# A change to a kernel

A Trainium2 kernel in raw Bass. Each change is traced through the code before it is run; then its result is given, and at the end why.

## The inputs

From the reference program:

~~~python
D_MODEL = 1024
BATCH = 1
SEQ = 1024
DEPTH = 1
DEC_BATCH = 8
DEC_SEQ = 8
PAST_LEN = 8192
PAGE_SIZE = 128
RW_HEAD = 64
RW_HEADS = D_MODEL // 128
RW_DIM = RW_HEADS * RW_HEAD
RW_DECAY_LORA = 64
RW_A_LORA = 64
RW_GATE_LORA = 128
RW_LN_EPS = 64e-5
RW_COLS = 3 * RW_DIM + RW_DECAY_LORA + RW_A_LORA + RW_GATE_LORA
SSM_DIM = D_MODEL
SSM_HEAD = 64
SSM_HEADS = SSM_DIM // SSM_HEAD
SSM_GROUPS = 2
SSM_STATE = 128
SSM_CONV = 4
SSM_CHUNK = 128
SSM_CONV_DIM = SSM_DIM + 2 * SSM_GROUPS * SSM_STATE
SSM_COLS = SSM_DIM + SSM_CONV_DIM + SSM_HEADS
GATE_COLS = 2 * D_MODEL
IN_COLS = RW_COLS + SSM_COLS + GATE_COLS
PEER_HEADS = 8
PEER_NKEYS = 128
PEER_EXPERTS = PEER_NKEYS * PEER_NKEYS
PEER_TOPK = 16
PEER_DKEY = 256
PEER_BLOCK = 128
NORM_EPS = 1e-6
kernel_name = 'rwkv7_mamba2_peer_hybrid_step'
~~~

The reference program's inputs, by name, type and shape:

~~~text
x_prompt: float32 [1, 1024, 1024]
x_sample: float32 [8, 8, 1024]
c_prompt: float32 [1, 1024]
c_sample: float32 [8, 1024]
state_shift: float32 [1, 8, 1024]
state_wkv: float32 [1, 8, 8, 64, 64]
state_conv: float32 [1, 8, 3, 1536]
state_ssm: float32 [1, 8, 16, 64, 128]
w_ada: float32 [1, 1024, 6144]
b_ada: float32 [1, 6144]
norm1_g: float32 [1, 1024]
w_in: float32 [1, 1024, 6416]
rw_mu: float32 [1, 1792]
rw_w0: float32 [1, 512]
rw_w2: float32 [1, 64, 512]
rw_a0: float32 [1, 512]
rw_a2: float32 [1, 64, 512]
rw_g2: float32 [1, 128, 512]
rw_k_k: float32 [1, 512]
rw_k_a: float32 [1, 512]
rw_r_k: float32 [1, 8, 64]
rw_ln_w: float32 [1, 512]
rw_ln_b: float32 [1, 512]
ssm_conv_w: float32 [1, 4, 1536]
ssm_conv_b: float32 [1, 1536]
ssm_dt_bias: float32 [1, 16]
ssm_A_log: float32 [1, 16]
ssm_D: float32 [1, 16]
ssm_norm_w: float32 [1, 1024]
w_pa: float32 [1, 512, 1024]
w_pb: float32 [1, 1024, 1024]
w_out: float32 [1, 1024, 1024]
norm2_g: float32 [1, 1024]
peer_wq: float32 [1, 1024, 2048]
peer_keys: float32 [1, 8, 2, 128, 128]
peer_u: float32 [1, 16384, 1024]
peer_v: float32 [1, 16384, 1024]
final_g: float32 [1024]
w_ada_f: float32 [1024, 2048]
b_ada_f: float32 [2048]
~~~

## The kernel

This version passes the check below. Parts that the changes do not touch are left out, as marked.

~~~python
from contextlib import ExitStack
import numpy as np
import concourse.bass as bass
from concourse import mybir
F32 = mybir.dt.float32
F32R = mybir.dt.float32r
I32 = mybir.dt.int32
U32 = mybir.dt.uint32
ALU = mybir.AluOpType
ACT = mybir.ActivationFunctionType
AX = mybir.AxisListType
P = 128
D = 1024
KC = D // P
# ... lines 15 to 32 left out
NCH = SEQ // CL
# ... lines 34 to 36 left out
PH, NK, TOPK = 8, 128, 16
# ... lines 38 to 49 left out
ROW = 4 * P + D
ROW_V = 2 * P
ROW_RUNS = ((0, ROW_V + D), (P, ROW_V + D), (ROW_V, ROW_V + D + P), (ROW_V, ROW))
# ... lines 53 to 62 left out
        self.sem, self.steps, self.n, self.lead = sem, list(steps), len(steps), lead
        assert len(set(steps)) == len(steps), steps
        self.next = 0
    def inc(self, step):
        assert self.steps[self.next % self.n] == step, (self.steps[self.next % self.n], step)
        self.next += 1
        return self.sem, 1
# ... lines 70 to 73 left out
    def now(self, step, r):
        return r * self.n + (self.n * self.lead + self.steps.index(step) + 1)
# ... lines 76 to 81 left out
def col_tile(q, rows=COL_TILE):
# ... lines 83 to 91 left out
        self.nc, self.ctx, self.io, self.sems, self.old = nc, ctx, io, [], []
# ... lines 93 to 101 left out
    def twin(self, name, shape, at=None):
# ... lines 103 to 109 left out
def scale_gain(k, at, g, tiles=slice(0, 8)):
    n, gains = tiles.stop - tiles.start, k.par[:, PCOLS[g]][:, tiles]
    part = k.mod[:, at + tiles.start:at + tiles.stop, :]
    return k.nc.vector.scalar_tensor_tensor(out=part, in0=part, scalar=1.0, in1=bc(gains.unsqueeze(2), [P, n, NCOND]),
                                            op0=ALU.add, op1=ALU.mult)
def phase_start(k, pj, low_at):
    nc, io = k.nc, k.io
    NSMP = NSEQ * DSEQ
    xh, xl = pj.xh, pj.xl
    with ExitStack() as ctx:
# ... lines 120 to 165 left out
        with nc.Block() as block:
# ... lines 167 to 263 left out
            def _(pe):
                def group(g):
                    pe.wait_ge(s_w[g % 2], 16 * (g // 2 + 1))
                    if g >= 2:
                        pe.wait_ge(s_row, g - 1)
                    for j in range(0, KC, COL_TILES):
                        for q in range(COL_TILES):
                            mm = nc.tensor.matmul(ps[g % 2][col_tile(q), :], k.cT[:, j + q, :], w[g % 2][:, j + q, :],
                                                  start=j == 0, stop=j == KC - COL_TILES)
                    mm.then_inc(s_mm, 1)
                def turn(g):
                    pe.wait_ge(s_row, g + 1)
                    if g >= 2:
                        pe.wait_ge(s_mod, g - 1)
                    for m in range(4):
                        mm = nc.tensor.matmul(pst[g % 2][:, m * NCOND:(m + 1) * NCOND], row[g % 2][:, m * P:(m + 1) * P],
                                              k.fold[:, 0:NCOND], start=True, stop=True)
                    mm.then_inc(s_turn, 1)
# ... lines 282 to 387 left out
def token_shift(dve, out, ext, mu, sub_done, wait_sub):
    for o, e in zip(out, ext):
        for ov, (prev, cur) in zip(token_views(o), predecessor_views(e)):
            last = dve.tensor_tensor(ov, prev, cur, ALU.subtract)
    last.then_inc(*sub_done)
    wait_sub()
    for o, e, m in zip(out, ext, mu):
        for ov, (_, cur) in zip(token_views(o), predecessor_views(e)):
            last = dve.scalar_tensor_tensor(out=ov, in0=ov, scalar=m, in1=cur, op0=ALU.mult, op1=ALU.add)
# ... lines 397 to 409 left out
        self.whole, self.size, self.at = whole, size, 0
# ... lines 411 to 419 left out
class Projection:
# ... lines 421 to 435 left out
        self.s_st = [k.sem(f"in_stored{i}") for i in range(2)]
# ... lines 437 to 439 left out
    def stored(self, eng, t):
# ... lines 441 to 482 left out
        io = self.k.io
# ... lines 484 to 508 left out
def phase_inputs(k, pj):
    nc, io = k.nc, k.io
    with ExitStack() as ctx:
# ... lines 512 to 524 left out
        rows = c_.take(SH, 3, T)
# ... lines 526 to 529 left out
        linv, lprev, cs, kk, rn, t1, kp, gate = (r_.take(P, T) for n in range(8))
# ... lines 531 to 552 left out
        s_st = k.sem("rwp_stored")
# ... lines 554 to 564 left out
        with nc.Block() as block:
# ... lines 566 to 642 left out
                            pe.wait_ge(AC.sem, AC.now("gate", r))
# ... lines 644 to 658 left out
            def _(act):
# ... lines 660 to 722 left out
                def turn(r, last):
# ... lines 724 to 730 left out
                    act.wait_ge(PE.sem, PE.now("gate", r))
# ... lines 732 to 751 left out
                    act.wait_ge(AC.sem, AC.now("gate", r))
# ... lines 753 to 944 left out
    for p_, rows in heads:
# ... lines 946 to 951 left out
    for p_, rows in heads:
# ... lines 953 to 957 left out
        for p_, rows in heads:
# ... lines 959 to 967 left out
        for p_, rows in heads:
# ... lines 969 to 972 left out
        for p_, rows in heads:
# ... lines 974 to 1017 left out
        part = lambda ap: ap[:, :, needed]
# ... lines 1019 to 1041 left out
        after = lambda *steps: [f"{s}_0" for s in steps]
# ... lines 1043 to 1056 left out
        io = self.k.io
# ... lines 1058 to 1064 left out
        self.rows = [right(f"rows{i}", [SH, 3, SL]) for i in range(2)]
# ... lines 1066 to 1073 left out
        rows = self.k.io["ssd_rows"]
# ... lines 1075 to 1078 left out
        for q, part in enumerate(halves()):
            eng.dma_start(self.d[part, :], bc(self.k.io["ssm_D"][q:q + 1, :], [64, KC])).then_inc(self.k.s_d, 16)
def phase_rw_prompt(k, rws, ssd):
    nc, io = k.nc, k.io
    BANK_Y, BANK_S, BANK_MOD = 0, 1, 2
    with ExitStack() as ctx:
# ... lines 1085 to 1110 left out
        R = NCH // 2
# ... lines 1112 to 1126 left out
        with nc.Block() as block:
# ... lines 1128 to 1337 left out
            def _(dve):
# ... lines 1339 to 1373 left out
                def sample_state_part():
# ... lines 1375 to 1387 left out
                    def add(p_):
                        dve.wait_ge(s_pair, p_ + 1)
                        v.tensor_tensor(St[:, :, p_, :], b.ps[:, SBANK[p_], :].rearrange("p (s t) -> p s t", s=NSEQ),
                                        St[:, :, p_, :], ALU.add).then_inc(s_pair_add, 1)
                    def scale(p_):
# ... lines 1393 to 1408 left out
def phase_ssd_prompt(k, ssd, smp, ob, d, z, S, s_out):
    nc, io = k.nc, k.io
    with ExitStack() as ctx:
        sb = lambda n, s: ctx.enter_context(nc.sbuf_tensor(f"sp_{n}", s, F32))
        two = lambda n, s: [sb(f"{n}{i}", s) for i in range(2)]
        inx, rows, csb, s_x, s_in = ssd.inx, ssd.rows, ssd.csb, ssd.s_x, ssd.s_in
# ... lines 1415 to 1435 left out
        with nc.Block() as block:
# ... lines 1437 to 1523 left out
            def _(dve):
                v = nc.vector
                def front(c):
# ... lines 1527 to 1538 left out
                    for g in range(SG):
                        hh = slice(8 * g, 8 * g + 8)
                        last = v.tensor_tensor(ce[h][:, hh, :], ce[h][:, hh, :], bc(inx[c % 3][:, 10 + g:11 + g, :], [P, 8, SL]), ALU.mult)
                    last.then_inc(*DF.inc("ce"))
                    dve.wait_ge(AF.sem, AF.done("dec", c))
                    for g in range(SG):
                        hh = slice(8 * g, 8 * g + 8)
                        last = v.tensor_tensor(w[h][:, hh, :], w[h][:, hh, :], bc(cb[h][:, g:g + 1, :], [P, 8, SL]), ALU.mult)
                    last.then_inc(*DF.inc("w"))
                def back(c):
                    h = c % 2
                    dve.wait_ge(PB.sem, PB.done("y", c))
                    for i in range(KC):
                        last = v.scalar_tensor_tensor(out=ob[:, i, tok(c)], in0=inx[c % 3][:, i, :], scalar=d[:, i:i + 1], in1=yv[:, i, :],
# ... lines 1553 to 1556 left out
                    for g in range(SG):
                        sv = S[:, 8 * g:8 * g + 8, :]
                        last = v.tensor_tensor(sv, sv, ps[:, 6 + g, :].rearrange("p (h m) -> p h m", h=8), ALU.add)
# ... lines 1560 to 1570 left out
        (_, zp), (_, zs) = predecessor_views(k.io["proj"][Z0 + i])
# ... lines 1572 to 1579 left out
        self.inx, self.rows = k.lasting("ss_in", [P, NXBC, L]), k.lasting("ss_rows", [SH, 3, L])
# ... lines 1581 to 1584 left out
        io = self.k.io
# ... lines 1586 to 1602 left out
def phase_ssd_samples_and_post(k, smp, oa, ob, d, z, mw, s_prompt):
    nc, io = k.nc, k.io
    L = NSEQ * DSEQ
    GT = KC // SG
    GH = SH // SG
# ... lines 1608 to 1614 left out
    with ExitStack() as ctx:
        sb = lambda n, s: ctx.enter_context(nc.sbuf_tensor(f"ss_{n}", s, F32))
        inx, rows, csb = smp.inx, smp.rows, smp.csb
        gate, bonus = ([sb(f"{n}{i}", [P, T]) for i in range(2)] for n in ("gate", "bonus"))
# ... lines 1619 to 1682 left out
        with nc.Block() as block:
            @block.sync
            def _(sp):
# ... lines 1686 to 1688 left out
                def load_gates(p_):
                    h = p_ % 2
                    if p_ >= 2:
                        sp.wait_ge(s_gate, p_ - 1)
                    sp.dma_start(gate[h][:, :], io["rw_gate"][p_]).then_inc(k.s_rw_in[h], 16)
                    sp.dma_start(bonus[h][:, :], io["rw_bonus"][p_]).then_inc(k.s_rw_in[h], 16)
# ... lines 1695 to 1735 left out
            def _(pe):
# ... lines 1737 to 1785 left out
                def heads(lo, hi):
                    for pair in range(lo // 2, hi // 2):
                        group = halves()[2 * pair // GH]
# ... lines 1789 to 1949 left out
            def _(dve):
# ... lines 1951 to 1969 left out
                def scale(g, tiles=range(GT)):
# ... lines 1971 to 2037 left out
def phase_merge(k, oa, ob, x1, xa, rounded, rstd, mw):
    nc, io = k.nc, k.io
    oa_r, ob_r, x1_r, xa_r = rounded
    as_f = lambda ap: ap.bitcast(F32)
    with ExitStack() as ctx:
        sb = lambda n, s, dt=F32: ctx.enter_context(nc.sbuf_tensor(f"mg_{n}", s, dt))
        def both(n, s):
            return sb(n, s), k.twin(f"mg_{n}_rounded", s)
# ... lines 2046 to 2090 left out
        with nc.Block() as block:
# ... lines 2092 to 2205 left out
            def _(act):
                copy = lambda out, in_: nc.scalar.activation(out, in_, ACT.Copy)
# ... lines 2208 to 2216 left out
                def gates(m):
# ... lines 2218 to 2254 left out
            def _(dve):
# ... lines 2256 to 2285 left out
                def scale(m):
# ... lines 2287 to 2305 left out
    (xp, xs), (yp, ys), (_, ts) = token_views(x), token_views(y), token_views(tmp)
# ... lines 2307 to 2312 left out
GTILES = 4
TG = GTILES * P
TD = T - TG
# ... lines 2316 to 2318 left out
def phase_scores(k, early, x1, rstd, xg, xd, val, idx):
    nc, io = k.nc, k.io
    NQ = 2 * PH
    with ExitStack() as ctx:
# ... lines 2323 to 2349 left out
        with nc.Block() as block:
# ... lines 2351 to 2380 left out
            def _(pe):
# ... lines 2382 to 2419 left out
                for g in range(SCORE_GROUPS):
                    if g >= 2:
                        pe.wait_ge(early.GE.sem, early.GE.now("all", g - 2))
                    early.group(pe, g, g)
            @block.scalar
            def _(act):
                def scores(i):
# ... lines 2427 to 2432 left out
                    nc.scalar.activation(sc[i % 2][0:LAST, NTILE - 1, :], flat_s[0:LAST, full:full + NK], ACT.Copy).then_inc(s_se, 1)
                def split(i):
# ... lines 2435 to 2437 left out
                    nc.scalar.activation(wh[part_of(i)][:, :, :], w[i % 2][:, :, :], ACT.Copy).then_inc(s_wh, 1)
                def high(kc):
# ... lines 2440 to 2445 left out
                    nc.scalar.activation(x[0][:, kc, to], x1[:, kc, of], ACT.Copy).then_inc(*NH.inc(name))
                early.credit(act, None, None)
                def evac(i):
# ... lines 2449 to 2453 left out
                    nc.scalar.activation(q[i % 2][:, TG + half:T], out[:, 2, 0:half], ACT.Copy).then_inc(s_qe, 1)
# ... lines 2455 to 2543 left out
NPAIRS = NK // 2
TB = 64
NTB = TD // TB
BATCH = 4
WEIGHT_PIECES = 4
SPREAD_GROUPS = 6
# ... lines 2550 to 2559 left out
class EarlyGroups:
# ... lines 2561 to 2563 left out
    def __init__(self, k, count):
        self.k, self.count = k, count
        self.s_u = [k.sem(f"eg_u{i}_loaded") for i in range(2)]
        self.s_st = [k.sem(f"eg_act{i}_stored") for i in range(2)]
        self.PU = Progress(k.sem("eg_u_products"), "all")
        self.GE = Progress(k.sem("eg_gelu"), "all", lead=self.RING)
        self.UH = Progress(k.sem("eg_u_high"), "all")
        self.UL = Progress(k.sem("eg_u_low"), "all")
# ... lines 2572 to 2596 left out
    def load(self, sp, g, par):
        if isinstance(g, int):
            g %= self.count
        sp.dma_start(self.u[par % 2][:, :, :], self.k.io["u"][g]).then_inc(self.s_u[par % 2], 16)
    def load_next(self, sp, g, par):
        if self.exists(g + 2):
            sp.wait_ge(self.UL.sem, self.UL.now("all", g))
            self.load(sp, g + 2, par)
    def store(self, sp, g, par):
        sp.wait_ge(self.GE.sem, self.GE.now("all", g))
        row = self.k.io["expert_rows"][g]
        sp.dma_start(row[:, 0:ROW_V], self.out[par % 2][:, 0:ROW_V]).then_inc(self.s_st[par % 2], 16)
        sp.dma_start(row[:, ROW_V + D:ROW], self.out[par % 2][:, ROW_V:TG]).then_inc(self.s_st[par % 2], 16)
    def all_stored(self, sp):
        for i in range(2):
            sp.wait_ge(self.s_st[i], 32 * (self.count // 2) + 32)
    def credit(self, act, pe, pool):
        if act:
            self.GE.credit(act)
            self.UH.credit(act)
            for i in range(2):
                act.sem_inc(self.s_st[i], 32)
# ... lines 2619 to 2622 left out
    def pair(self, par, number):
        return self.RING // 2 * number + par // 2
    def high(self, act, g, par, number):
        if self.exists(g):
            act.wait_ge(self.s_u[par % 2], 16 * self.pair(par, number) + 16)
            self.k.nc.scalar.activation(self.uh[self.part(g, par)][:, :, :], self.u[par % 2][:, :, :], ACT.Copy).then_inc(*self.UH.inc("all"))
    def low(self, pool, g, par):
        if self.exists(g):
            pool.wait_ge(self.UH.sem, self.UH.now("all", g))
            at = self.part(g, par)
            self.k.nc.gpsimd.tensor_tensor(self.ul[at][:, :, :], self.u[par % 2][:, :, :], self.uh[at][:, :, :].bitcast(F32),
                                           ALU.subtract).then_inc(*self.UL.inc("all"))
    def products(self, pe, g, par):
        pe.wait_ge(self.UL.sem, self.UL.now("all", g))
        pe.wait_ge(self.GE.sem, self.GE.earlier("all", self.depth, g))
        at = self.part(g, par)
# ... lines 2639 to 2641 left out
        last.then_inc(*self.PU.inc("all"))
    def group(self, pe, g, par):
        for _ in self.products(pe, g, par):
            pass
    def gelu(self, act, g, par, number):
        act.wait_ge(self.PU.sem, self.PU.now("all", g))
        act.wait_ge(self.s_st[par % 2], 32 * self.pair(par, number) + 32)
        self.k.nc.scalar.activation(self.out[par % 2][:, :], self.ps[par][:, :], ACT.Gelu).then_inc(*self.GE.inc("all"))
# ... lines 2650 to 2652 left out
def phase_topk(k, early, val, idx, selT, where, gates):
# ... lines 2654 to 2656 left out
    with ExitStack() as ctx:
# ... lines 2658 to 2679 left out
        DG = Progress(k.sem("tk_dve_gathered"), *common, "flat", "where", "sum", "rec", "gate")
        DD = Progress(k.sem("tk_dve_dense"), *common, "sum", "rec", "gate")
        early.banks(ctx, "tke")
        def select(v, j, jj, slot, n, DV, done, done_before):
# ... lines 2684 to 2724 left out
            for side in range(2):
# ... lines 2726 to 2728 left out
                for h in range(PH):
                    e_ = eq[r, TOPK * h:TOPK * h + TOPK, :]
                    last = v.tensor_tensor(e_, e_, bc(idh[:, h, side, :].unsqueeze(1), [n, TOPK, TOPK]), ALU.mult)
# ... lines 2732 to 2747 left out
            gate = out[r, 2, :] if dense else gates[:, bass.ds(jj, 1), :].rearrange("p a k -> p (a k)")
            v.tensor_tensor(gate.rearrange("p (h a) -> p h a", h=PH), prob[r, :, :],
                            bc(ssum[r, :].unsqueeze(2), [n, PH, TOPK]), ALU.mult).then_inc(*DV.inc("gate"))
# ... lines 2751 to 2764 left out
        with nc.Block() as block:
# ... lines 2766 to 2787 left out
            def _(act):
# ... lines 2789 to 2792 left out
                def body(j, jj, slot, n, DV, groups):
# ... lines 2794 to 2800 left out
                    if DV is DD:
# ... lines 2802 to 2804 left out
                        nc.scalar.activation(dst, ps[slot][:, 0:3 * P].rearrange("p (q t) -> p q t", q=3)[:, :, 0:n],
                                             ACT.Copy).then_inc(*AC.inc("sel"))
                tiles(act, body)
            @block.tensor
            def _(pe):
                PE.credit(pe)
                def body(j, jj, slot, n, DV, groups):
                    for g, par, _ in groups:
                        early.group(pe, g, par)
                    if DV is DD:
                        pe.wait_ge(DV.sem, DV.now("gate", jj))
# ... lines 2816 to 2821 left out
            def _(dve):
# ... lines 2823 to 2828 left out
                def body(j, jj, slot, n, DV, groups):
                    def done(S_, step):
                        dve.wait_ge(S_.sem, S_.now(step, j if S_ is EX else jj))
# ... lines 2832 to 2839 left out
def phase_spread(k, early, selT):
    nc, io = k.nc, k.io
    AHEAD = 2
    RING = AHEAD * BATCH
    NB = TB // BATCH
    BANKS = 2
    SG_ = SPREAD_GROUPS
    FILL = SG_ * 3 * KC // NB
    NHOT = NTB * NB
    PIECES = WEIGHT_PIECES
    HALF = BATCH // 2
    LOW, HIGH = 2, 3
    with ExitStack() as ctx:
# ... lines 2853 to 2862 left out
        EACH, ERING = 2 * SG_, early.RING
# ... lines 2864 to 2867 left out
        s_st = k.s_weights_stored = [k.sem(f"wt_stored{i}") for i in range(2)]
        batches = [f"batch{n}" for n in range(NB)]
        hots = [f"hot{n}" for n in range(NB)]
        CP = Progress(k.sem("wt_high_copied"), *batches)
        OH = Progress(k.sem("wt_onehots"), *[s for pair in zip(hots, batches) for s in pair])
        GA = Progress(k.sem("wt_gated"), *batches)
        PE = Progress(k.sem("wt_matmul"), *batches)
        EV = Progress(k.sem("wt_evac"), *batches)
        def blocks(eng, body):
            with eng.Fori(0, NTB // 2) as r:
                for h in range(2):
                    body(2 * r + h, h, r)
            body(NTB - 1, 0, NTB // 2)
        def in_line(body):
            for b in range(NTB):
                body(b, b % 2, b // 2)
        def group(r, h, i):
            g = TOPK_EARLY + SG_ * h + i
            return EACH * r + g, g % ERING, EACH // ERING * r + g // ERING
# ... lines 2887 to 2890 left out
        with nc.Block() as block:
            @block.gpsimd
            def _(pool):
# ... lines 2894 to 2897 left out
                def body(b, slot, r):
                    for i in range(SG_):
                        g, par, _ = group(r, slot, i)
                        early.low(pool, g + ERING, par)
                blocks(pool, body)
            @block.sync
            def _(sp):
                def store_piece(b, slot, i):
# ... lines 2906 to 2933 stand in the diff
                OH.credit(dve)
                def split(n, lo, hi):
                    dve.wait_ge(s_high, n)
                    w = selT[:, LOW, lo:hi]
# ... lines 2938 to 2945 left out
                def add_low(m):
                    b, n = divmod(m, NB)
                    dve.wait_ge(CP.sem, CP.now(batches[n], b))
                    out = stage[b % 2][:, :, n * BATCH:(n + 1) * BATCH]
                    v.tensor_tensor(out, out, ps[:, m % BANKS, :, 0, :].rearrange("p t f -> p f t"),
                                    ALU.add).then_inc(*EV.inc(batches[n]))
# ... lines 2952 to 2956 left out
                for m in range(NHOT):
# ... lines 2958 to 2969 left out
                    onehots(one2[:, at:at + BATCH, :], 1, col, col + BATCH).then_inc(*OH.inc(batches[n]))
# ... lines 2971 to 2973 left out
            def _(pe):
                PE.credit(pe)
                def body(b, slot, r):
                    u_steps = (step for i in range(SG_) for step in early.products(pe, *group(r, slot, i)[:2]))
                    for n in range(NB):
                        if b == 0:
                            for _ in range(FILL):
                                next(u_steps)
                        pe.wait_ge(OH.sem, OH.now(batches[n], b))
                        pe.wait_ge(GA.sem, GA.now(batches[n], b))
                        pe.wait_ge(EV.sem, EV.back(n, BANKS, b))
# ... lines 2985 to 2987 left out
                        mm.then_inc(*PE.inc(batches[n]))
# ... lines 2989 to 2995 left out
            def _(act):
# ... lines 2997 to 2999 left out
                for i in range(2):
                    act.sem_inc(s_st[i], 16)
                FINISHED = {-(-3 * KC * (i + 1) // FILL) - 1: i for i in range(SG_)}
                def rounded(lo, hi):
                    nc.scalar.activation(selT[:, HIGH, lo:hi].bitcast(F32R), selT[:, LOW, lo:hi], ACT.Copy).then_inc(s_high, 1)
                def gate(m):
# ... lines 3006 to 3011 left out
                    last.then_inc(*GA.inc(batches[n]))
                def copy_high(b, slot, r, n):
                    if n == 0:
                        act.wait_ge(s_st[slot], 16 * PIECES * r + 16)
                    act.wait_ge(PE.sem, PE.now(batches[n], b))
                    nc.scalar.activation(stage[slot][:, :, n * BATCH:(n + 1) * BATCH],
                                         ps[:, n % BANKS, :, 1, :].rearrange("p t f -> p f t"),
                                         ACT.Copy).then_inc(*CP.inc(batches[n]))
# ... lines 3020 to 3032 left out
SLOTS = 2
NSLOT = SLOTS * GTILES
def phase_experts_and_final(k, first, x, where, gates, acc, acc_tok):
    nc, io = k.nc, k.io
    with ExitStack() as ctx:
# ... lines 3038 to 3048 left out
        rows = [sb(f"rows{i}", [P, length[i % GTILES]]) for i in range(NSLOT)]
        rows_end = nc.sbuf_base
        here = [sb(f"here{i}", [P, GTILES, SLOTS], U32) for i in range(2)]
        gate = [sb(f"gate{i}", [P, GTILES, SLOTS]) for i in range(2)]
        wsp = sb("wsp", [P, NSLOT])
        psa = [ctx.enter_context(nc.psum_tensor(f"ex_psa{i}", [P, 512], F32)) for i in range(2)]
        pso = [ctx.enter_context(nc.psum_tensor(f"ex_pso{i}", [P, 2, 512], F32)) for i in range(3)]
        s_u = [k.sem(f"ex_u{s}_loaded") for s in range(2)]
        s_v = k.s_v_first
        s_g = [k.sem(f"ex_g{s}_loaded") for s in range(2)]
        s_here = k.sem("ex_here_staged")
        s_row = [k.sem(f"ex_rows{i}_loaded") for i in range(NSLOT)]
        s_zero = k.sem("ex_acc_zeroed")
        jobs = [f"u{s}{c}" for s in range(2) for c in range(2)]
        outs = [f"d{n}" for n in range(KC)]
        PU = Progress(k.sem("ex_u_products"), *jobs)
        PV = Progress(k.sem("ex_v_products"), *outs)
        GE = Progress(k.sem("ex_gelu"), *jobs)
# ... lines 3067 to 3074 left out
        GS = Progress(k.sem("ex_slot_gates"), "all")
        WS = Progress(k.sem("ex_slot_weights"), *[f"x{i}" for i in range(NSLOT)])
        SX = Progress(k.sem("ex_slot_added"), *[f"x{i}" for i in range(NSLOT)], lead=2)
# ... lines 3078 to 3081 left out
        xf, at = over("x", [KC, T], rows_at)
        pick, at = over("pick", [COL_TILES, P], at)
        rs, at = over("rstd", [2, QD], at)
        assert at <= rows_end, (at, rows_end)
        sq, at = over("square", [KC, TD], k.squares_at)
# ... lines 3087 to 3093 left out
        FP = Progress(k.sem("fin_pe"), *each_m("turn"), "sum_g", "spread_g", "sum_d", "spread_d")
# ... lines 3095 to 3097 left out
                      "norm_s", "scale_s", "y_s", *[f"{n}{m + i}" for m in range(0, KC, 2) for i, n in ((1, "norm_d"), (0, "norm_d"), (1, "y_d"))])
        at_of = lambda eng: (lambda S_, step: eng.wait_ge(S_.sem, S_.done(step)))
        s_st = k.sem("fin_stored")
        R = NPAIRS // 2 - 1
# ... lines 3102 to 3115 stand in the diff
            first.all_stored(eng)
# ... lines 3117 to 3124 stand in the diff
                    for s in range(2):
                        sp.wait_ge(VL.sem, VL.now(f"v{s}", r - 1))
                        sp.dma_start(vt[s][:, :], io["v"][2 * r + s]).then_inc(s_v[s], 16)
                def load_gates(r, first=False):
                    for s in range(2):
                        if not first:
                            sp.wait_ge(MU.sem, MU.now(f"w{s}", r - 1))
                        grp = 2 * r + s
                        sl = slice(grp, grp + 1) if isinstance(grp, int) else bass.ds(grp, 1)
                        sp.dma_start(g[s][:, :, :], io["weights"][:, :, sl, :].rearrange("b p e t -> p b (e t)")).then_inc(s_g[s], 16)
                for s in range(2):
                    sp.sem_inc(s_u[s], 16)
                load_u(1)
# ... lines 3138 to 3145 stand in the diff
                sp.wait_ge(SX.sem, SLOTS_DONE)
                for s_part, part in ((s_xg, slice(0, TG)), (s_xd, slice(TG, T))):
                    for i in range(KC // 2):
                        sp.dma_start(xf[:, 2 * i:2 * i + 2, part], io["x1"][:, 2 * i:2 * i + 2, part]).then_inc(s_part[i], 16)
                for i in range(KC // 2):
                    sp.wait_ge(FA.sem, FA.done(f"y_g{2 * i + 1}"))
                    sp.dma_start(io["y_out"][:, 2 * i:2 * i + 2, 0:TG], xf[:, 2 * i:2 * i + 2, 0:TG]).then_inc(s_st, 16)
                sp.wait_ge(FD.sem, FD.done("y_s"))
                sp.dma_start(io["y_out"][:, :, SEQ:T], xf[:, :, SEQ:T]).then_inc(s_st, 16)
                for m in range(KC):
                    S_ = FD if m % 2 else FA
                    sp.wait_ge(S_.sem, S_.done(f"y_d{m}"))
                    sp.dma_start(io["y_out"][:, m, TG:SEQ], xf[:, m, TG:SEQ]).then_inc(s_st, 16)
                sp.wait_ge(s_st, 16 * (KC // 2 + 1 + KC))
            @block.gpsimd
            def _(pool):
                table = io["expert_rows"].rearrange("a b d -> (a b) d")
                index = lambda ap: bass.IndirectOffsetOnAxis(ap=ap, axis=0)
# ... lines 3164 to 3166 left out
                def turn(r, par):
                    pool.wait_ge(s_zero, one)
                    pool.reg_alu(one, one, 1, ALU.max)
                    pool.wait_ge(SX.sem, SX.earlier(f"x{NSLOT - 1}", 2, r))
                    nc.gpsimd.tensor_copy(here[par][:, :, :], where[:, :, bass.ds(SLOTS * r, SLOTS)]).then_inc(s_here, 1)
                    pool.wait_ge(s_here, r + 1)
                    pool.reg_alu(one, one, 1, ALU.max)
                    for i in range(NSLOT):
                        j, t = divmod(i, GTILES)
                        pool.wait_ge(SX.sem, SX.before(f"x{i}", r))
# ... lines 3177 to 3183 stand in the diff
            def _(pe):
                def u_job(ug, j):
                    r, _, _ = ug
                    s, c = divmod(j, 2)
                    if c == 0:
                        pe.wait_ge(UL.sem, UL.now(f"u{s}", r))
                    pe.wait_ge(GE.sem, GE.back(j, 2, r))
                    for mm in group_products(nc, psa[c], uh[s], ul[s], x, *DENSE_CHUNKS[c]):
                        last = mm
                    last.then_inc(*PU.inc(jobs[j]))
                def v_job(vg, n):
                    r, par, _ = vg
                    if n == 0:
                        pe.wait_ge(VL.sem, VL.now("v1", r))
                        pe.wait_ge(WL.sem, WL.now("w1", r))
                    free = AD.now(outs[n - 3], r) if n >= 3 else AD.before(outs[LAST_IN_BANK[n]], r)
                    pe.wait_ge(AD.sem, free)
                    ch = slice(n * P, (n + 1) * P)
                    passes = [(a_[s][par], b_[s][par]) for s in range(2) for a_, b_ in ((vh, wh), (vh, wl), (vl, wh))]
                    for i, (a_, b_) in enumerate(passes):
                        for c, (lo, hi) in enumerate(DENSE_CHUNKS):
                            mm = nc.tensor.matmul(pso[n % 3][:, c, 0:hi - lo], a_[:, ch], b_[:, lo:hi],
                                                  start=i == 0, stop=i == len(passes) - 1)
                    mm.then_inc(*PV.inc(outs[n]))
                def both(ug, vg):
# ... lines 3209 to 3214 stand in the diff
                    if m == 0:
                        pe.wait_ge(SX.sem, SLOTS_DONE)
                        pe.wait_ge(GE.sem, GE.now("u11", LAST_R))
                    elif m >= 2:
                        at(FD, f"res_g{m - 2}")
                    for t in range(GTILES):
                        mm = nc.tensor.transpose(psa[m % 2][:, t * P:(t + 1) * P], acc_tok[:, t, m * P:(m + 1) * P], k.ident[:, :])
                    mm.then_inc(*FP.inc(f"turn{m}"))
# ... lines 3223 to 3248 left out
                def closing(vg):
                    for n in range(4):
                        v_job(vg, n)
                        turn(2 * n)
                        turn(2 * n + 1)
                    v_job(vg, 4)
                    gathered_sums()
                    v_job(vg, 5)
                    v_job(vg, 6)
                    spread(0, "g")
                    v_job(vg, 7)
                    dense_sums()
# ... lines 3261 to 3267 stand in the diff
                def u_high(r, s):
                    act.wait_ge(s_u[s], 16 * r + 16)
                    copy(uh[s][:, :, :], u[s][:, :, :]).then_inc(*UH.inc(f"u{s}"))
                def v_high(r, par, s):
                    act.wait_ge(s_v[s], 16 * r + 16)
                    copy(vh[s][par][:, :], vt[s][:, :]).then_inc(*VH.inc(f"v{s}"))
                def gelu(r, s, c):
                    a, b = DENSE_CHUNKS[c]
                    act.wait_ge(PU.sem, PU.now(f"u{s}{c}", r))
                    if c == 0:
                        act.wait_ge(WL.sem, WL.before(f"w{s}", r))
                    nc.scalar.activation(w[s][:, a:b], psa[c][:, 0:b - a], ACT.Gelu).then_inc(*GE.inc(f"u{s}{c}"))
                def w_high(r, par, s):
                    act.wait_ge(MU.sem, MU.now(f"w{s}", r))
                    copy(wh[s][par][:, :], w[s][:, :]).then_inc(*WH.inc(f"w{s}"))
                def group(ug, more=True):
                    r, par, _ = ug
                    copy(gate[par][:, :, :], gates[:, :, bass.ds(SLOTS * r, SLOTS)]).then_inc(*GS.inc("all"))
                    for s in range(2):
                        gelu(r, s, 0)
                        v_high(r, par, s)
                        gelu(r, s, 1)
                        if more:
                            u_high(r + 1, s)
                        w_high(r, par, s)
                def first_group(ug):
                    r, par, _ = ug
                    copy(gate[par][:, :, :], gates[:, :, bass.ds(SLOTS * r, SLOTS)]).then_inc(*GS.inc("all"))
                    for s in range(2):
                        gelu(r, 0, s)
                        v_high(r, par, s)
                    gelu(r, 1, 0)
                    u_high(r + 1, 0)
                    gelu(r, 1, 1)
# ... lines 3302 to 3307 stand in the diff
                    nc.scalar.activation(part, sums, ACT.Ln, scale=1.0 / D, bias=k.const[:, 0:1]).then_inc(*FA.inc(f"ln_{g}"))
                def rstd(part, g):
                    at(FA, f"ln_{g}")
                    nc.scalar.activation(part, part, ACT.Exp, scale=-0.5).then_inc(*FA.inc(f"rstd_{g}"))
                def shifted(m, part, g):
                    a, b = k.mod[:, SCF + m, :], k.mod[:, SHF + m, :]
                    at(FD, f"norm_{g}{m}")
                    nc.scalar.activation(xf[:, m, part], xf[:, m, part], ACT.Identity, scale=a[:, 0:1], bias=b[:, 0:1]).then_inc(*FA.inc(f"y_{g}{m}"))
                def closing(vg):
                    act.wait_ge(SX.sem, SLOTS_DONE)
                    copy(pick[:, :, :], bc(k.ident[:, 0:P:COL_TILE].unsqueeze(2), [P, COL_TILES, P])).then_inc(*FA.inc("pick"))
# ... lines 3319 to 3331 left out
                        shifted(m, slice(0, TG), "g")
                    for m in range(0, KC, 2):
                        shifted(m, slice(TG, SEQ), "d")
                for S_ in (GE, UH, VH, WH, GS):
# ... lines 3336 to 3343 stand in the diff
                subtract = lambda out, in0, in1: v.tensor_tensor(out, in0, in1, ALU.subtract)
                def u_low(r, s):
                    dve.wait_ge(UH.sem, UH.now(f"u{s}", r))
                    subtract(ul[s][:, :, :], u[s][:, :, :], as_f32(uh[s][:, :, :])).then_inc(*UL.inc(f"u{s}"))
                def v_low(r, par, s):
                    dve.wait_ge(VH.sem, VH.now(f"v{s}", r))
                    subtract(vl[s][par][:, :], vt[s][:, :], as_f32(vh[s][par][:, :])).then_inc(*VL.inc(f"v{s}"))
                def weigh(r, s):
                    dve.wait_ge(s_g[s], 16 * r + 16)
                    dve.wait_ge(GE.sem, GE.now(f"u{s}1", r))
                    v.tensor_tensor(w[s][:, :], w[s][:, :], flat(g[s][:, :, :]), ALU.mult).then_inc(*MU.inc(f"w{s}"))
                def w_low(r, par, s):
                    dve.wait_ge(WH.sem, WH.now(f"w{s}", r))
                    subtract(wl[s][par][:, :], w[s][:, :], as_f32(wh[s][par][:, :])).then_inc(*WL.inc(f"w{s}"))
                def add(vg, n):
                    if vg is None:
                        return
                    r, _, _ = vg
                    dve.wait_ge(PV.sem, PV.now(outs[n], r))
                    dve.wait_ge(AD.sem, AD.before(outs[n], r))
                    a_ = acc[:, n, :].rearrange("p (c t) -> p c t", c=2)
                    v.tensor_tensor(a_, pso[n % 3][:, :, 0:DHALF], a_, ALU.add).then_inc(*AD.inc(outs[n]))
                def slot_weight(r, par, i):
                    j, t = divmod(i, GTILES)
                    at = ROW_ACT[t] - ROW_RUNS[t][0]
                    dve.wait_ge(s_row[i], 16 * r + 16)
                    if i == 0:
                        dve.wait_ge(GS.sem, GS.now("all", r))
                    v.tensor_tensor_reduce(out=rows[i][:, at:at + P], in0=rows[i][:, at:at + P], in1=k.ident[:, :],
                                           scale=gate[par][:, t, j:j + 1], scalar=0.0, op0=ALU.mult, op1=ALU.add,
                                           accum_out=wsp[:, i:i + 1]).then_inc(*WS.inc(f"x{i}"))
                def slot(r, par, i):
                    t = i % GTILES
                    at = ROW_V - ROW_RUNS[t][0]
                    dve.wait_ge(WS.sem, WS.now(f"x{i}", r))
                    dve.wait_ge(SX.sem, SX.back(i, GTILES, r))
                    v.scalar_tensor_tensor(out=acc_tok[:, t, :], in0=rows[i][:, at:at + D], scalar=wsp[:, i:i + 1],
                                           in1=acc_tok[:, t, :], op0=ALU.mult, op1=ALU.add).then_inc(*SX.inc(f"x{i}"))
                def group(ug, vg, more=True):
                    r, par, number = ug
                    slots = iter(range(NSLOT))
                    def two_slots():
                        pair = [next(slots), next(slots)]
                        for i in pair:
                            slot_weight(r, par, i)
                        for i in pair:
                            slot(r, par, i)
                    two_slots()
                    add(vg, 0)
                    two_slots()
                    v_low(r, par, 0)
                    add(vg, 1)
                    weigh(r, 0)
                    two_slots()
                    w_low(r, par, 0)
                    if more:
                        u_low(r + 1, 0)
                    add(vg, 2)
                    v_low(r, par, 1)
                    weigh(r, 1)
                    add(vg, 3)
                    w_low(r, par, 1)
                    add(vg, 4)
                    two_slots()
                    for n in range(5, KC):
                        add(vg, n)
                    if more:
                        u_low(r + 1, 1)
                def first_group(ug):
                    r, par, number = ug
                    v_low(r, par, 0)
                    v_low(r, par, 1)
                    u_low(r + 1, 0)
                    for s in range(2):
# ... lines 3418 to 3428 stand in the diff
                x_smp, acc_smp = xf[:, :, SEQ:T], acc[:, :, dense:TD]
                def gathered_residual(m):
                    if m % 2 == 0:
                        dve.wait_ge(s_xg[m // 2], 16)
                    at(FP, f"turn{m}")
# ... lines 3434 to 3454 left out
                def closing(vg):
                    for n in range(4):
                        add(vg, n)
                        gathered_residual(2 * n)
                        gathered_residual(2 * n + 1)
                    for n in range(4, KC):
                        add(vg, n)
# ... lines 3462 to 3475 left out
                        v.tensor_scalar(xf[:, m + 1, TG:SEQ], xf[:, m + 1, TG:SEQ], a[:, 0:1], b[:, 0:1], ALU.mult,
                                        ALU.add).then_inc(*FD.inc(f"y_d{m + 1}"))
                for S_ in (UL, VL, MU, WL, AD, WS, SX):
                    S_.credit(dve)
# ... lines 3480 to 3489 stand in the diff
        for name, shape in (("proj", (PROJ_TILES + 1, P, TX)), ("rwc", (NCH + 1, P, 5, NPAIR, CL)),
                            ("rw_gate", (NPAIR, P, T)), ("rw_bonus", (NPAIR, P, T)), ("rw_y", (NCH + 1, P, NPAIR, CL)),
                            ("xbc", (NXBC, P, T)), ("ssd_rows", (SH, 3, T)), ("x1", (P, KC, T)),
                            ("weights", (NTB, NK, NK, TB)), ("expert_rows", (NK, NK, ROW))):
            io[name] = nc.dram_tensor(name, shape, F32, kind="Internal").ap()
        k.copied = NK - COPY_CHUNK * NCH
        k.par = k.lasting("par", [P, NPAR])
# ... lines 3497 to 3557 left out
        with ExitStack() as mixer:
# ... lines 3559 to 3561 left out
            gates = sb("gates", [P, GTILES, PH * TOPK])
# ... lines 3563 to 3568 left out
            k.s_v_first = [k.sem(f"ex_v{s}_loaded") for s in range(2)]
# ... lines 3570 to 3583 left out
            acc_tok = sb("acc_tok", [P, GTILES, D])
# ... lines 3585 to 3644 left out
    arrays, io = {}, {}
    for name, a in _arrays(inputs).items():
        arrays["in_" + name] = a
        io[name] = nc.dram_tensor("in_" + name, a.shape, _mybir.dt.from_np(a.dtype), kind="ExternalInput").ap()
    for name, shape in _OUTS.items():
        io[name] = nc.dram_tensor("out_" + name, shape, F32, kind="ExternalOutput").ap()
# ... lines 3651 to 3663 left out
~~~

## The check

Each version is built for the chip and then run in the instruction-level simulator with its race detector on. The run must end, and the outputs must be finite and agree with the reference within bounds. A version can fail by a data race, a semaphore race, a deadlock, NaN or inf, wrong values, a read of memory that it has not written, or a refusal by the build. The simulator fills memory that was never written with NaN and refuses most reads of bytes that still belong to an earlier tile.

## Change 1, to the kernel above

~~~diff
--- before.py
+++ after.py
@@ -2906,28 +2906,31 @@
                     f = slice(NK // PIECES * i, NK // PIECES * (i + 1))
                     sp.dma_start(io["weights"][b][:, f, :].rearrange("e f t -> e (f t)"),
                                  stage[slot][:, f, :].rearrange("p f t -> p (f t)")).then_inc(s_st[slot], 16)
-                def groups_beside_store(r, h, stored):
+                def first_v_and_last_block():
+                    sp.wait_ge(s_st[1], 16 * (PIECES * (NTB // 2) + 1))
+                    for s in range(2):
+                        sp.dma_start(k.v_first[s][:, :], io["v"][s]).then_inc(k.s_v_first[s], 16)
+                    sp.wait_ge(EV.sem, EV.now(batches[-1], NTB - 1))
+                    for i in range(PIECES):
+                        store_piece(NTB - 1, 0, i)
+                def groups_beside_store(r, h, stored, last=False):
                     if stored is not None:
                         sp.wait_ge(EV.sem, EV.now(batches[-1], stored))
                     for i in range(SG_):
                         g, par, _ = group(r, h, i)
                         early.load_next(sp, g + 2, par)
+                        if last and i == SG_ - 1:
+                            first_v_and_last_block()
                         early.store(sp, g, par)
                         if stored is not None and i < PIECES:
                             store_piece(stored, (h - 1) % 2, i)
-                def pair(r):
+                def pair(r, last=False):
                     for h in (1, 2):
-                        groups_beside_store(r, h, 2 * r + (h - 1))
+                        groups_beside_store(r, h, 2 * r + (h - 1), last and h == 2)
                 groups_beside_store(0, 0, None)
                 with sp.Fori(0, NTB // 2 - 1) as r:
                     pair(r)
-                pair(NTB // 2 - 1)
-                sp.wait_ge(s_st[1], 16 * (PIECES * (NTB // 2) + 1))
-                for s in range(2):
-                    sp.dma_start(k.v_first[s][:, :], io["v"][s]).then_inc(k.s_v_first[s], 16)
-                sp.wait_ge(EV.sem, EV.now(batches[-1], NTB - 1))
-                for i in range(PIECES):
-                    store_piece(NTB - 1, 0, i)
+                pair(NTB // 2 - 1, last=True)
             @block.vector
             def _(dve):
                 v = nc.vector
@@ -3102,14 +3105,18 @@
         LAST_R = NPAIRS - 1
         SLOTS_DONE = SX.now(f"x{NSLOT - 1}", LAST_R)
         LAST_IN_BANK = [max(n for n in range(KC) if n % 3 == i) for i in range(3)]
-        def schedule(eng, first, both, last):
+        def schedule(eng, first, both, last, second=None):
             first((0, 0, 0))
-            with eng.Fori(0, R) as r:
+            if second:
+                second((1, 1, 0), (0, 0, 0))
+                both((2, 0, 1), (1, 1, 0))
+            with eng.Fori(1 if second else 0, R) as r:
                 both((2 * r + 1, 1, r), (2 * r, 0, r))
                 both((2 * r + 2, 0, r + 1), (2 * r + 1, 1, r))
             both((NPAIRS - 1, 1, R), (NPAIRS - 2, 0, R))
             last((NPAIRS - 1, 1, R))
         as_f32 = lambda ap: ap.bitcast(F32)
+        is_last = lambda ug: isinstance(ug[0], int) and ug[0] == NPAIRS - 1
         def gates_and_rows_stored(eng):
             eng.wait_ge(k.s_weights_stored[0], 16 * (WEIGHT_PIECES * (NTB // 2 + 1) + 1))
             eng.wait_ge(k.s_weights_stored[1], 16 * (WEIGHT_PIECES * (NTB // 2) + 1))
@@ -3117,8 +3124,8 @@
         with nc.Block() as block:
             @block.sync
             def _(sp):
-                def load_u(r):
-                    for s in range(2):
+                def load_u(r, part=(0, 1)):
+                    for s in part:
                         sp.wait_ge(UL.sem, UL.now(f"u{s}", r - 1))
                         sp.dma_start(u[s][:, :, :], io["u"][2 * r + s]).then_inc(s_u[s], 16)
                 def load_v(r):
@@ -3138,8 +3145,12 @@
                 gates_and_rows_stored(sp)
                 load_gates(0, True)
                 load_v(1)
+                load_u(2, (0,))
                 load_gates(1)
-                with sp.Fori(1, NPAIRS - 1) as r:
+                load_u(2, (1,))
+                load_v(2)
+                load_gates(2)
+                with sp.Fori(2, NPAIRS - 1) as r:
                     load_u(r + 1)
                     load_v(r + 1)
                     load_gates(r + 1)
@@ -3177,7 +3188,10 @@
                         pool.reg_alu(one, one, 1, ALU.max)
                         pool.indirect_dma_start(rows[i][:, :], None, table, index(here[par][:, t, j:j + 1]),
                                                 element_offset=ROW_RUNS[t][0]).then_inc(s_row[i], 16)
-                with pool.Fori(0, NPAIRS // 2) as r:
+                turn(0, 0)
+                pool.wait_ge(s_u[0], 48)
+                turn(1, 1)
+                with pool.Fori(1, NPAIRS // 2) as r:
                     for par in range(2):
                         turn(2 * r + par, par)
             @block.tensor
@@ -3209,6 +3223,12 @@
                     for n in range(KC):
                         if n < len(jobs):
                             u_job(ug, n)
+                        v_job(vg, n)
+                def second(ug, vg):
+                    u_job(ug, 0)
+                    for n in range(KC):
+                        if n + 1 < len(jobs):
+                            u_job(ug, n + 1)
                         v_job(vg, n)
                 at = at_of(pe)
                 def turn(m):
@@ -3261,7 +3281,7 @@
                     spread(1, "d")
                 PU.credit(pe)
                 PV.credit(pe)
-                schedule(pe, lambda ug: [u_job(ug, j) for j in range(len(jobs))], both, closing)
+                schedule(pe, lambda ug: [u_job(ug, j) for j in range(len(jobs))], both, closing, second)
             @block.scalar
             def _(act):
                 copy = lambda out, in_: nc.scalar.activation(out, in_, ACT.Copy)
@@ -3302,6 +3322,25 @@
                     w_high(r, par, 0)
                     w_high(r, par, 1)
                     u_high(r + 1, 1)
+                def first_slots():
+                    for i in range(GTILES):
+                        at = ROW_V - ROW_RUNS[i][0]
+                        act.wait_ge(WS.sem, WS.now(f"x{i}", 0))
+                        nc.scalar.activation(acc_tok[:, i, :], rows[i][:, at:at + D], ACT.Copy, scale=wsp[:, i:i + 1]).then_inc(*SX.inc(f"x{i}"))
+                def second_group(ug):
+                    r, par, _ = ug
+                    copy(gate[par][:, :, :], gates[:, :, bass.ds(SLOTS * r, SLOTS)]).then_inc(*GS.inc("all"))
+                    gelu(r, 0, 0)
+                    v_high(r, par, 0)
+                    gelu(r, 0, 1)
+                    first_slots()
+                    u_high(r + 1, 0)
+                    w_high(r, par, 0)
+                    gelu(r, 1, 0)
+                    v_high(r, par, 1)
+                    gelu(r, 1, 1)
+                    u_high(r + 1, 1)
+                    w_high(r, par, 1)
                 at = at_of(act)
                 def ln(part, sums, g):
                     at(FP, f"sum_{g}")
@@ -3336,8 +3375,8 @@
                     S_.credit(act)
                 for s in range(2):
                     act.sem_inc(*UH.inc(f"u{s}"))
-                with_last = lambda ug, vg: group(ug, more=not isinstance(ug[0], int))
-                schedule(act, first_group, with_last, closing)
+                with_last = lambda ug, vg: group(ug, more=not is_last(ug))
+                schedule(act, first_group, with_last, closing, lambda ug, vg: second_group(ug))
             @block.vector
             def _(dve):
                 v = nc.vector
@@ -3418,11 +3457,40 @@
                         weigh(r, s)
                         w_low(r, par, s)
                     u_low(r + 1, 1)
-                    for i in range(0, NSLOT, 2):
-                        for j in (i, i + 1):
-                            slot_weight(r, par, j)
-                        for j in (i, i + 1):
-                            slot(r, par, j)
+                def second_group(ug, vg):
+                    r, par, _ = ug
+                    for i in range(GTILES):
+                        slot_weight(0, 0, i)
+                    dve.wait_ge(SX.sem, SX.now(f"x{GTILES - 1}", 0))
+                    for i in range(GTILES, NSLOT):
+                        slot_weight(0, 0, i)
+                        slot(0, 0, i)
+                        if i > GTILES:
+                            add(vg, i - GTILES - 1)
+                    slots = iter(range(NSLOT))
+                    def two_slots():
+                        pair = [next(slots), next(slots)]
+                        for i in pair:
+                            slot_weight(r, par, i)
+                        for i in pair:
+                            slot(r, par, i)
+                    two_slots()
+                    add(vg, 3)
+                    v_low(r, par, 0)
+                    weigh(r, 0)
+                    two_slots()
+                    add(vg, 4)
+                    w_low(r, par, 0)
+                    u_low(r + 1, 0)
+                    v_low(r, par, 1)
+                    weigh(r, 1)
+                    add(vg, 5)
+                    w_low(r, par, 1)
+                    two_slots()
+                    add(vg, 6)
+                    two_slots()
+                    add(vg, 7)
+                    u_low(r + 1, 1)
                 at = at_of(dve)
                 smp = lambda ap: ap.rearrange("p m (s t) -> p m s t", s=NSEQ)
                 cond = lambda first: bc(k.mod[:, first:first + KC, 1:NCOND].unsqueeze(3), [P, KC, NSEQ, DSEQ])
@@ -3480,10 +3548,9 @@
                 for s in range(2):
                     dve.sem_inc(*UL.inc(f"u{s}"))
                 v.memset(acc[:, :, :], 0.0).then_inc(s_zero, 1)
-                v.memset(acc_tok[:, :, :], 0.0).then_inc(s_zero, 1)
                 first.all_stored(dve)
-                dve.wait_ge(s_zero, 2)
-                schedule(dve, first_group, lambda ug, vg: group(ug, vg, more=not isinstance(ug[0], int)), closing)
+                dve.wait_ge(s_zero, 1)
+                schedule(dve, first_group, lambda ug, vg: group(ug, vg, more=not is_last(ug)), closing, second_group)
 def program(nc, io):
     with ExitStack() as ctx:
         k = Core(nc, ctx, io)
~~~

### Trace

1. The hunks, in order:
 - `phase_spread` sync: the first v load and the stores of the last block move before the last `early.store`. Touches `k.v_first`, `stage[0]`, `s_st`, `EV`.
 - `schedule` gains `second`, with pairs 1 and 2 unrolled; `is_last` is new.
 - Expert sync: `load_u` takes a part; turn-2 loads are unrolled. Touches `u`, `vt`, `g`, `s_u`, `s_v`, `s_g`.
 - Pool: turns 0 and 1 are unrolled, with a wait on `s_u[0]` between them.
 - PE: `second` puts two u jobs ahead of the v jobs.
 - Act: `first_slots` writes `acc_tok` from `rows` and `wsp` and increments `SX`; `second_group` is new.
 - Vector: the slots of r=0 move from `first_group` to `second_group`; the `acc_tok` memset goes and `s_zero` ends at 1.

2. Spread stores. T = 1024+64 gives TD = 576, NTB = 9, NTB//2 = 4. `pair(3, last=True)` with h=2 stores block 7 from `stage[1]` at i=0..3. At i=5 comes the wait `s_st[1]` >= 16*(16+1) = 272. Blocks 1, 3, 5, 7 at four pieces each plus the 16 credit make 272, all issued by i=3. It is met.

3. Can `EV.now(batches[-1], 8)` wait on the store now held behind it? Block 8 needs `copy_high` with `s_st[0]` >= 16*4*4+16 = 272: blocks 0, 2, 4, 6, already issued. The last group's gelu waits for the store of the previous user of `out[par % 2]`, two groups back, issued at i=3. `load_next` still precedes. Nothing printed for block 8 needs the last store, so no cycle.

4. Sync used to pass `GE` of the last group before loading `v_first`; now only the previous group's `GE` and the `s_st[1]` wait precede it. Could `v_first` lie over bytes of the last group? Its allocation is left out. The explicit guard is on `stage[1]`, whose last user, block 7, is stored by 272, and block 8 uses `stage[0]`. The last store was not awaited before either, only issued. No printed line shows an overlap.

5. Schedule. R = 64//2-1 = 31. Order: first 0; second (1,0); both (2,1); loop r=1: (3,2), (4,3); r=30: (61,60), (62,61); then (63,62) and last 63. Every pair appears once. Pair 2 is now an integer, so the old test `not isinstance(ug[0], int)` would have dropped its u work; `is_last` compares with 63 and keeps it.

6. `SX` construction. Its steps are x0..x7, lead 2. `inc` asserts the step order while building. The scalar block is built before the vector block: act takes x0..x3, then vector x4..x7 in `second_group`, then x0..x7 for r=1. The assertion holds, and each loop body adds whole eights.

7. `SX` at run time. Credit 2*8 = 16; act's x0..x3 take it to 17..20. Vector's `SX.now("x3",0)` is 16+4 = 20. Vector increments x4 only after that wait, so increments from the two engines cannot interleave. Act's first increment follows `WS` x0, which follows vector's credits in program order. Pool's turn 1 waits 17+i before refilling `rows[i]`, exactly act's read for i<4 and vector's for i>=4. No count can be met by a wrong increment.

8. `acc_tok` without memset. Act writes `acc_tok[:, i, :]` for i=0..3, all GTILES tiles in full width D, as `rows * wsp`. Vector's `slot(0,0,4)` reads tile 0 after the 20 wait. The first value equals 0 + product, so the sum is unchanged. `wsp` and `rows` reach act through `WS.now("x{i}",0)`, whose producer waited on `s_row[i]` >= 16. The Trainium skill's ScalarE page allows a `[128,1]` pointer scale, and a plain copy is among that engine's operations.

9. `s_zero`. One memset remains, so vector's wait of 1 is met. Pool waits on register `one`; its initialisation is left out, but `reg_alu(one, one, 1, ALU.max)` keeps it at its value or 1, and the name fits 1.

10. Pool's `s_u[0]` >= 48. Sync adds 16, `load_u(1)` makes 32, `load_u(2,(0,))` makes 48. That load waits for `UL` u0 of r=1, done in vector's `first_group`, with no need of turn 1. Before it, `load_v(1)` waits only `VL` of r=0, also in `first_group`. Could load 3 disturb the count before pool waits? It needs `UL` u0 of r=2, which vector issues after the first four slots of r=1, which need pool's turn 1. So it is ordered.

11. Deadlock walk for pair 1. PE: u jobs 0 and 1 need `UL` u0 and `GE` of r=0 jobs 2 and 3. Act: gelu(1,0,0), `v_high` (`s_v[0]` >= 32, from `load_v(1)`), gelu(1,0,1), then `first_slots`. PE's v0 needs `VL` and `WL` of r=0, done; u_job 2 needs `GE` u00, u_job 3 `GE` u01, both before act's slots. Vector: slot weights 0..3 (turn 0), wait 20, slots 4..7 with adds 0, 1, 2. PE's v3 needs add 0. The slots of r=1 need turn 1, which is free.
 Then `weigh(1,0)` needs `load_gates(1)` (`MU` r=0, done); `w_low` needs act's `u_high(2,0)` (48) and `w_high` after that weigh. `u_high(2,1)` needs `load_u(2,(1,))`, waiting on `UL` u1 r=1, the end of `first_group`. `w_high` for s=1 then needs `MU` w1, from vector's `weigh(1, 1)`, which waits for `load_gates(1)` and for act's gelu before that `w_high`. No cycle.

12. Buffer reuse. `u_high(2,s)` follows `gelu(1,s,1)`, hence PE's last read of `uh[s]` and `ul[s]`. `gate[0]` is rewritten by act's group 2 after `w_high(1,1,1)` waited for `MU` w1 of r=1; vector's weigh comes after every r=0 slot weight. `gate[1]` at r=3 is covered by `MU` w1 of r=2, issued after `second_group`. `vh`, `wh` of par 0 at r=2 follow gelu(2,0,0), and PE's u_job(2,0) stands after all v jobs of r=0. `w[s]` waits `WL.before`. `here[0]` at turn 2 waits x7 of r=0. All close.

13. Order of the other Progress steps in second: `GE` u00, u01, u10, u11; `VH` v0, v1; `UH` u0, u1; `WH` w0, w1; `MU`, `VL`, `WL`, `UL` 0 then 1; adds 0..7 once. Sync's loads for r=2 end with gates 2, and `Fori(2, 63)` starts at load 3 up to 63. None missing or doubled.

14. Weighing. The riskiest access is act's write into unzeroed `acc_tok` with shared `SX`; `dve.wait_ge(SX.sem, SX.now(f"x{GTILES - 1}", 0))` closes both the data and the count. What remains open is the placement of `v_first`, in lines left out. The forecast is a pass.

Verdict before the run: it passes the check (chance of passing: 86 in 100).

### Result

The version passed the check.

## Why change 1 passed

A near version deadlocked:

~~~text
DeadlockException: Deadlock detected!
simulate(): machine quiescent with 42 timeline(s) still parked — deadlock:
  core 0 I-24779: parked on SemWait { wait: SyncWait { sync_type: semaphore, id: 236, ant_name: Some("ex_v_low"), wait_mode: sem_ge_reg, wait_value: None, wait_reg: Some("SP_tmp_24766") }, receive_overhead_ns: 0 }
  core 0 I-25074: parked on SemWait { wait: SyncWait { sync_type: semaphore, id: 242, ant_name: Some("ex_slot_added"), wait_mode: sem_ge_reg, wait_value: None, wait_reg: Some("Pool_tmp_25071") }, receive_overhead_ns: 8 }
[cut]
~~~

From that version to this one:

~~~diff
--- before.py
+++ after.py
@@ -3117,4 +3117,5 @@
             last((NPAIRS - 1, 1, R))
         as_f32 = lambda ap: ap.bitcast(F32)
+        is_last = lambda ug: isinstance(ug[0], int) and ug[0] == NPAIRS - 1
         def gates_and_rows_stored(eng):
             eng.wait_ge(k.s_weights_stored[0], 16 * (WEIGHT_PIECES * (NTB // 2 + 1) + 1))
@@ -3375,5 +3376,5 @@
                 for s in range(2):
                     act.sem_inc(*UH.inc(f"u{s}"))
-                with_last = lambda ug, vg: group(ug, more=not isinstance(ug[0], int))
+                with_last = lambda ug, vg: group(ug, more=not is_last(ug))
                 schedule(act, first_group, with_last, closing, lambda ug, vg: second_group(ug))
             @block.vector
@@ -3550,5 +3551,5 @@
                 first.all_stored(dve)
                 dve.wait_ge(s_zero, 1)
-                schedule(dve, first_group, lambda ug, vg: group(ug, vg, more=ug[0] is not NPAIRS - 1), closing, second_group)
+                schedule(dve, first_group, lambda ug, vg: group(ug, vg, more=not is_last(ug)), closing, second_group)
 def program(nc, io):
     with ExitStack() as ctx:
~~~

The riskiest place is pair 2, unrolled into `both((2, 0, 1), (1, 1, 0))`. Its number is a plain integer although it is not the last pair. `is_last` also tests `ug[0] == NPAIRS - 1` (63), and both engines use it, so for pair 2 scalar issues `u_high(3, s)` and vector the matching `u_low(3, s)`.

In the near version scalar kept `not isinstance(ug[0], int)`, false for 2, and skipped both `u_high(3, s)`. Vector's `ug[0] is not NPAIRS - 1` was true for 2, so `u_low(r + 1, 0)` waited for a `UH` step never issued. Tensor's `u_job` for pair 3 needs that `UL`, and scalar's `gelu` for pair 3, which stands before its next `u_high`, needs tensor's product.

The two printed waits fit. Vector stops before `v_low(r, par, 1)`, so `load_v(3)` parks on `ex_v_low`. Six of pair 2's eight slots are done, so `turn(3, 1)` likely parks on `ex_slot_added` at x6. The part of the message printed here does not show the parked vector wait.

The rule comes from the code: where a producer step is skipped, its consumer's wait for that count must be skipped too, unless another increment, such as a `sem_inc`, supplies the count. The slot handoff also holds: scalar increments x0..x3, and vector waits for 20 before x4.

The trace in hindsight. The forecast was right. Step 5 decided it: it saw that the old integer test "would have dropped its u work" for pair 2, the mechanism behind the near version's deadlock. Steps 7, 10 and 11 closed the other live risks. Recounted: R = 31, the `SX` values 17 to 20 and 48 on `s_u[0]` all hold.



Step 4 rested on the unprinted placement of `v_first`, step 7 on the unprinted `before`, and step 9 on the unprinted start value of `one`. The run settles these three for the simulator only; the chip was not run.

To carry over. When a loop's first trips are unrolled with plain integers, check every test that took an integer index to mean the last trip. Check on each engine that producer and consumer skip the same steps.
